# A change to a kernel

A Trainium2 kernel in raw Bass for eight cores. Each change is traced through the code before it is run; then its result is given, and at the end why.

## The inputs

From the reference program:

~~~python
D_MODEL = 1024
BATCH = 16
SEQ = 4096
DEPTH = 2
DEC_BATCH = 8
DEC_SEQ = 64
PAST_LEN = 4096
D_MIX = D_MODEL
POOL_WIDTH = D_MIX // 2
POOL_GROUPS = 4
POOL_GROUP_DIM = POOL_WIDTH // POOL_GROUPS
POOL_WINDOWS = (2, 4, 8, 16)
POOL_KEEP = max(POOL_WINDOWS) - 1
SGU_WIDTH = D_MIX - POOL_WIDTH
SGU_HEADS = 4
SGU_HEAD_DIM = SGU_WIDTH // SGU_HEADS
SGU_CHUNK = 128
D_IN = POOL_WIDTH + 2 * SGU_WIDTH
D_FF = 4 * D_MODEL
N_MOD = 6
EPS = 1e-6
def setup_inputs(seed: int = 0) -> dict:
    key = jax.random.key(seed)
    ks = jax.random.split(key, 20)
    f32 = jnp.float32
    nrm = lambda k, shape: jax.random.normal(k, shape, f32)
    return {
        "x_prompt": nrm(ks[0], (BATCH, SEQ, D_MODEL)),
        "x_sample": nrm(ks[1], (DEC_BATCH, DEC_SEQ, D_MODEL)),
        "state_pool": nrm(ks[2], (DEPTH, DEC_BATCH, POOL_KEEP, POOL_WIDTH)),
        "c_prompt": nrm(ks[3], (BATCH, D_MODEL)),
        "c_sample": nrm(ks[4], (DEC_BATCH, D_MODEL)),
        "w_ada": nrm(ks[5], (DEPTH, D_MODEL, N_MOD * D_MODEL)) * (0.5 * D_MODEL ** -0.5),
        "b_ada": nrm(ks[6], (DEPTH, N_MOD * D_MODEL)) * 0.02,
        "norm_mix_g": 1.0 + 0.05 * nrm(ks[7], (DEPTH, D_MODEL)),
        "w_in": nrm(ks[8], (DEPTH, D_MODEL, D_IN)) * D_MODEL ** -0.5,
        "w_pool": nrm(ks[9], (DEPTH, POOL_GROUPS, POOL_GROUP_DIM, POOL_GROUP_DIM)) * POOL_GROUP_DIM ** -0.5,
        "pool_scale": 1.0 + 0.1 * nrm(ks[10], (DEPTH, POOL_WIDTH)),
        "v_norm_g": 1.0 + 0.05 * nrm(ks[11], (DEPTH, SGU_WIDTH)),
        "v_norm_b": 0.02 * nrm(ks[12], (DEPTH, SGU_WIDTH)),
        "w_spatial": nrm(ks[13], (DEPTH, SGU_HEADS, SGU_CHUNK, SGU_CHUNK)) * SGU_CHUNK ** -0.5,
        "b_spatial": 1.0 + 0.1 * nrm(ks[14], (DEPTH, SGU_HEADS, SGU_CHUNK)),
        "w_out": nrm(ks[15], (DEPTH, D_MIX, D_MODEL)) * D_MIX ** -0.5,
        "norm_ffn_g": 1.0 + 0.05 * nrm(ks[16], (DEPTH, D_MODEL)),
        "w_ff1": nrm(ks[17], (DEPTH, D_MODEL, D_FF)) * D_MODEL ** -0.5,
        "w_ff2": nrm(ks[18], (DEPTH, D_FF, D_MODEL)) * D_FF ** -0.5,
        "final_norm_g": 1.0 + 0.05 * nrm(ks[19], (D_MODEL,)),
    }
~~~

## The kernel

This version passes the check below. Parts that the changes do not touch are left out, as marked.

~~~python
import numpy as np
from contextlib import ExitStack
import concourse.bass as bass
import concourse.mybir as mybir
from concourse.bass_utils import run_bass_kernel_spmd
F32 = mybir.dt.float32
BF16 = mybir.dt.bfloat16
AF = mybir.ActivationFunctionType
ALU = mybir.AluOpType
NCORES = 8
D = 1024
KD = 8
DEPTH = 2
SEQ = 4096
DEC = 64
NTOK = 2 * SEQ + DEC
TILE = 1024
TILEW = TILE + 64
SUB = 512
EPS = 1e-6
RING = 5
NTI = 8
NTL = NTI * DEPTH
NBANK = 8
NNF = 3
NRF = 2
POOL_W = (2, 4, 8, 16)
C_C = 0
C_BADA = 24
C_GMIX = 120
C_GFFN = 136
C_GFIN = 152
C_PSC = 160
C_GV = 168
C_BV = 176
C_INV = 184
NSMALL = 248
# ... lines 38 to 49 left out
        self.cn = min(128, self.n)
        self.nch = self.n // self.cn
def subs_of(ti):
    return [Sub(ti, s) for s in range(3 if ti == NTI - 1 else 2)]
# ... lines 54 to 71 left out
NORM_NO = {key: n for n, key in enumerate(norm_order())}
NORM_AT = list(norm_order())
H_NO = {key: n for n, key in enumerate(k for k in NORM_AT if k[2])}
def fin_no(i, s):
    if i // DEPTH == NTI - 1 and s:
        return 2 * (i // DEPTH) + 3 - s
    return 2 * (i // DEPTH) + s
def build_nc():
    nc = bass.Bass("TRN2", target_bir_lowering=False)
    dt_in = lambda n, s: nc.dram_tensor(n, s, F32, kind="ExternalInput").ap()
    dt_out = lambda n, s: nc.dram_tensor(n, s, F32, kind="ExternalOutput").ap()
# ... lines 83 to 99 left out
    wo_fold = nc.dram_tensor("wo_fold", [DEPTH, 2, 128, 4096], BF16).ap()
    with ExitStack() as es:
        sb = lambda n, s, d: es.enter_context(nc.sbuf_tensor(n, s, d))
        sem = lambda n: es.enter_context(nc.semaphore(n))
        xs = [sb("xs%d" % j, [128, KD, SUB], F32) for j in range(3)] + [sb("xs3", [128, KD, DEC], F32)]
        h = sb("h", [128, KD, TILEW], BF16)
        Z = sb("Z", [128, 16 * TILEW], BF16)
        hid = Z[:, :].rearrange("p (f t) -> p f t", f=16)
        yab = Z[:, 0:8 * TILEW].rearrange("p (k t) -> p k t", k=8)
        u_t = Z[:, 8 * TILEW:12 * TILEW].rearrange("p (k t) -> p k t", k=4)
        n_t = Z[:, 12 * TILEW:12 * TILEW + 2048].rearrange("p (c n) -> p c n", c=4)
# ... lines 111 to 116 left out
        sgu = sb("sgu", [128, SUB], F32)
# ... lines 118 to 130 left out
        mod = sb("mod", [128, DEPTH, 48, 3], F32)
        gm1 = sb("gm1", [128, DEPTH, KD, 3], F32)
        gm2 = sb("gm2", [128, DEPTH, KD, 3], F32)
        WT = sb("WT", [128, DEPTH * 4, 128], BF16)
        maskb = sb("maskb", [128, 128], BF16)
        Bt = sb("Bt", [128, DEPTH * 4, 128], F32)
# ... lines 137 to 142 left out
        ps = [es.enter_context(nc.psum_tensor("ps%d" % i, [128, 512], F32)) for i in range(8)]
        WTraw = Z[:, 3 * TILEW:3 * TILEW + 1024].rearrange("p (a t) -> p a t", t=128)
        bsr = [rf[l][:, :] for l in range(DEPTH)]
        bank_full = [sem("bank_full%d" % b) for b in range(NBANK)]
        bank_free = [sem("bank_free%d" % b) for b in range(NBANK)]
# ... lines 148 to 160 left out
        pad_done, pool_step, d_done, fix_step = sem("pad_done"), sem("pool_step"), sem("d_done"), sem("fix_step")
        pair_done, pair_step = sem("pair_done"), sem("pair_step")
        st_done, mv_done = sem("st_done"), sem("mv_done")
        sd_inv, shift_done = sem("sd_inv"), sem("shift_done")
        n_done, yb_done, hid_done = sem("n_done"), sem("yb_done"), sem("hid_done")
# ... lines 166 to 168 left out
        G = {}
        F1_NO = {}
        FREES = []
        SIDE_FREES = []
        FOLD_AT = {}
        def bank(key):
            G[key] = len(G)
            return G[key] % NBANK, G[key] // NBANK
        def on_side(l, j):
            return (l == 0 and j >= 4) or (l == 1 and j < 10)
        def f1_order(subs, fcs):
            for fc in fcs:
                yield subs[0], fc
            for fc in fcs:
                for sub in subs[1:]:
                    yield sub, fc
        def f2_order(subs, ms):
            for m in ms:
                yield subs[0], m
            for m in ms:
                for sub in subs[1:]:
                    yield sub, m
        def full(key):
            return bank_full[G[key] % NBANK], G[key] // NBANK + 1
        def evicted(key):
            return bank_free[G[key] % NBANK], G[key] // NBANK + 1
        def rows_in(sub, k):
            if sub.q == 1:
                return x_first[k // 2], 16
            return x_in[sub.xj][k // 2], 16 * (sub.q // 3 + (sub.xj != 1))
        def col(c):
            return smallp[:, c:c + 1]
        def sub_no(i, s):
            return 2 * i + s + (1 if i == NTL - 1 else 0)
        def chunks_before(i, s):
            n = 4 * (2 * i + min(s, 2))
            return n + (1 if i == NTL - 1 else 0)
        def tensor_program(e):
            count = {"block": 0, "side": 0, "f1": 0}
            def block_ready(kk):
                i = count["block"]
                count["block"] += 1
                e.wait_ge(ring_full[i % RING], 16 * (i // RING + 1))
                return ring[i % RING][:, :].rearrange("p (k n) -> p k n", k=kk)
            def block_freed(key):
                FREES.append(key)
            def side_ready():
                i = count["side"]
                count["side"] += 1
                e.wait_ge(side_full[i % 2], 16 * (i // 2 + 1))
                return side[i % 2].rearrange("p (k n) -> p k n", k=8)
            def bank_ready(key):
                b, nb = bank(key)
                if nb:
                    e.wait_ge(bank_free[b], nb)
                return b
            def spatial_bias(l):
                b = bank_ready(("bt", l))
                for hh in range(4):
                    ins = e.matmul(ps[b][:, hh * 128:(hh + 1) * 128], ones[:, :], WT[:, l * 4 + hh, :], start=True, stop=True)
                ins.then_inc(bank_full[b], 1)
            def ada_block(l, j):
                blk = side_ready() if on_side(l, j) else block_ready(8)
                b = bank_ready(("ada", l, j))
                for m in range(4):
                    for k in range(KD):
                        ins = e.matmul(ps[b][:, m * 3:m * 3 + 3], blk[:, k, m * 128:(m + 1) * 128], scb[:, k, :],
                                       start=k == 0, stop=k == KD - 1)
                ins.then_inc(bank_full[b], 1)
                if on_side(l, j):
                    SIDE_FREES.append(("ada", l, j))
                else:
                    block_freed(("ada", l, j))
            def stats(i, sub, which):
                n, no = sub.n, NORM_NO[(i, sub.s, which)]
                b = bank_ready(("st", i, sub.s, which))
                e.wait_ge(sum_step, 7 * (no + 1))
                e.matmul(ps[b][:, :n], ones[:, :], sums[no % 2][:, :n], start=True, stop=True).then_inc(bank_full[b], 1)
            def pool_in(i, sub, blk, gs=range(4)):
                for g in gs:
                    b = bank_ready(("a", i, sub.s, g))
                    for k in range(KD):
                        ins = e.matmul(ps[b][:, :sub.n], blk[:, k, g * 128:(g + 1) * 128], h[:, k, sub.c0:sub.c0 + sub.n],
                                       start=k == 0, stop=k == KD - 1)
                    ins.then_inc(bank_full[b], 1)
            def gate_u(i, sub, blk):
                for m in range(4):
                    b = bank_ready(("u", i, sub.s, m))
                    for k in range(KD):
                        ins = e.matmul(ps[b][:, :sub.n], blk[:, k, m * 128:(m + 1) * 128], h[:, k, sub.c0:sub.c0 + sub.n],
                                       start=k == 0, stop=k == KD - 1)
                    ins.then_inc(bank_full[b], 1)
            def gate_v(i, sub, blk, c):
                t = sub.c0 + c * sub.cn
                b = bank_ready(("v", i, sub.s, c))
                for k in range(KD):
                    if c == 0:
                        e.wait_ge(h_done, 8 * H_NO[(i, sub.s, 1)] + k + 1)
                    ins = e.matmul(ps[b][0:sub.cn, :], h[:, k, t:t + sub.cn], blk[:, k, :], start=k == 0, stop=k == KD - 1)
                ins.then_inc(bank_full[b], 1)
            def spatial(i, sub):
                l, cn = i % DEPTH, sub.cn
                e.wait_ge(n_done, chunks_before(i, sub.s) + sub.nch)
                for hh in range(4):
                    b = bank_ready(("sp", i, sub.s, hh))
                    for c in range(sub.nch):
                        ins = e.matmul(ps[b][:, c * cn:(c + 1) * cn], n_t[0:cn, c, hh * 128:(hh + 1) * 128],
                                       WT[0:cn, l * 4 + hh, 0:cn], start=True, stop=True)
                    ins.then_inc(bank_full[b], 1)
            def fold(l, half, blk):
                for g in range(4):
                    b = bank_ready(("wo", l, half, g))
                    e.matmul(ps[b][:, :], wpool[:, l * 4 + g, :], blk[:, g, :], start=True, stop=True).then_inc(bank_full[b], 1)
            def out_proj(i, sub, m, blk):
                if m == 0:
                    e.wait_ge(pair_done, sub_no(i, sub.s) + 1)
                    e.wait_ge(d_done, 3 * (sub_no(i, sub.s) + 1))
                    e.wait_ge(yb_done, 4 * (sub_no(i, sub.s) + 1))
                if i < DEPTH and m % 4 == 0:
                    for g in range(4):
                        e.wait_ge(*evicted(("wo", i, m // 4, g)))
                b = bank_ready(("o", i, sub.s, m))
                c = m % 4 * 128
                for k in range(KD):
                    ins = e.matmul(ps[b][:, :sub.n], blk[:, k, c:c + 128], yab[:, k, sub.c0:sub.c0 + sub.n],
                                   start=k == 0, stop=k == KD - 1)
                ins.then_inc(bank_full[b], 1)
            def ff_up(i, half, sub, fc, blk):
                b = bank_ready(("f1", i, half, sub.s, fc))
                F1_NO[(i, half, sub.s, fc)] = count["f1"]
                count["f1"] += 1
                c = fc % 4 * 128
                for k in range(KD):
                    if half == 0 and fc == 0:
                        e.wait_ge(h_done, 8 * H_NO[(i, sub.s, 2)] + k + 1)
                    ins = e.matmul(ps[b][:, :sub.n], blk[:, k, c:c + 128], h[:, k, sub.c0:sub.c0 + sub.n],
                                   start=k == 0, stop=k == KD - 1)
                ins.then_inc(bank_full[b], 1)
            def ff_down(i, half, sub, m, blk):
                if m == 0:
                    e.wait_ge(hid_done, F1_NO[(i, half, sub.s, 15)] + 1)
                b = bank_ready(("f2", i, half, sub.s, m))
                c = m % 2 * 128
                for fc in range(16):
                    ins = e.matmul(ps[b][:, :sub.n], blk[:, fc, c:c + 128], hid[:, fc, sub.c0:sub.c0 + sub.n],
                                   start=fc == 0, stop=fc == 15)
                ins.then_inc(bank_full[b], 1)
            e.wait_ge(ones_done, 1)
            e.wait_ge(scb_done, 1)
# ... lines 318 to 321 left out
            for i in range(NTL):
                ti, l = divmod(i, DEPTH)
                subs = subs_of(ti)
                A, B, C = subs[0], subs[1], (subs[2] if len(subs) > 2 else None)
# ... lines 326 to 336 left out
                if i == 0:
                    stats(i, B, 1)
                bU = block_ready(8)
                gate_u(i, A, bU)
                if i == 0:
                    ada_block(0, 4)
                for c in range(4):
                    gate_v(i, B, bV, c)
                if i == 0:
                    e.wait_ge(wt_done, 1)
                    for l1 in range(DEPTH):
                        spatial_bias(l1)
                if C:
                    stats(i, C, 1)
                spatial(i, A)
                pool_in(i, B, bA)
                bO = []
                if i < DEPTH:
                    e.wait_ge(wpool_done, 4 * DEPTH)
                    FOLD_AT[(l, 0)] = count["block"]
                    FOLD_AT[(l, 1)] = count["block"] + 1
                    bO.append(block_ready(8))
                    fold(l, 0, bO[0])
                gate_u(i, B, bU)
                if i == 0:
                    ada_block(0, 5)
                if C:
                    gate_v(i, C, bV, 0)
# ... lines 365 to 377 left out
                        bO.append(block_ready(8))
                        fold(l, 1, bO[1])
                    if i == 0 and m in (3, 5, 7):
                        ada_block(0, 6 + (m - 3) // 2)
                for m in range(8):
                    out_proj(i, B, m, bO[m // 4])
                    if i == 0 and m == 1:
                        ada_block(0, 9)
                    if m == 2:
                        stats(i, A, 2)
                    if C and m == 4:
                        spatial(i, C)
                if C:
                    for m in range(8):
                        out_proj(i, C, m, bO[m // 4])
                block_freed(("o", i, subs[-1].s, 3))
                block_freed(("o", i, subs[-1].s, 7))
                f1 = []
                for sub, fc in f1_order(subs, range(12)):
                    if sub is A and fc % 4 == 0:
                        f1.append(block_ready(8))
                    ff_up(i, 0, sub, fc, f1[fc // 4])
                    if sub is A and fc == 5:
                        stats(i, B, 2)
                    if C and sub is A and fc == 7:
                        stats(i, C, 2)
                for fb in range(3):
                    block_freed(("f1", i, 0, subs[-1].s, fb * 4 + 3))
                blk = block_ready(8)
                for sub, fc in f1_order(subs, range(12, 16)):
                    ff_up(i, 0, sub, fc, blk)
                block_freed(("f1", i, 0, subs[-1].s, 15))
                if i < DEPTH:
                    ada_block(l, 10)
                    ada_block(l, 11)
                for mb in range(4):
                    blk = block_ready(16)
# ... lines 415 to 454 left out
                    block_freed(("f2", i, 1, 1, mb * 2 + 1))
            stats(NTL - 1, B, 0)
        def scalar_program(e):
            count = {"nf": 0, "rf": 0, "sq": 0}
            def table(name):
                e.preload_act_table_set(name)
            def square(i, sub, which, k):
                n, no = sub.n, count["sq"]
                count["sq"] += 1
                if no >= 4:
                    e.wait_ge(sum_step, 7 * ((no - 4) // 8) + max(1, (no - 4) % 8))
                if which == 2:
                    e.wait_ge(*evicted(("o", i, sub.s, k)))
                elif which == 1 and i % DEPTH == 0:
                    if sub.sample:
                        e.wait_ge(x_s_in, 16)
                    else:
                        e.wait_ge(*rows_in(sub, k))
                else:
                    e.wait_ge(*evicted(("f2", i - which, 1, sub.s, k)))
                e.activation(out=sf[k % 4][:, :n], in_=xs[sub.xj][:, k, :n], func=AF.Square).then_inc(sq_done, 1)
            def root(i, sub, which):
                no, n = NORM_NO[(i, sub.s, which)], sub.n
                if no >= 2:
                    j, s, w = NORM_AT[no - 2]
                    if w:
                        e.wait_ge(nf_done, 8 * (H_NO[(j, s, w)] + 1))
                    else:
                        e.wait_ge(fin_done, 8 * (fin_no(j, s) + 1))
                key = ("st", i, sub.s, which)
                b, r = G[key] % NBANK, rs[no % 2]
                e.wait_ge(*full(key))
                e.activation(out=r[:, :n], in_=ps[b][:, :n], func=AF.Abs_reciprocal_sqrt, bias=EPS, scale=1.0 / D).then_inc(bank_free[b], 1)
            def affine(i, sub, which, k):
                l, n, no = i % DEPTH, sub.n, count["nf"]
                gm, j0 = (gm1, 0) if which == 1 else (gm2, 24)
                count["nf"] += 1
                if k == 0:
                    if i < DEPTH:
                        e.wait_ge(gm_done, 2 * l + which)
                        e.wait_ge(*evicted(("ada", l, j0 // 4 + 1)))
                        e.wait_ge(*evicted(("ada", l, j0 // 4)))
                    if which == 2:
                        e.wait_ge(*full(("u", i, sub.s, 3)))
                    elif i > 0 and not (sub.sample and i == NTL - 2):
                        e.wait_ge(*full(("f1", i - 1, 1, sub.s, 15)))
                e.wait_ge(nf_done, no + 1)
                e.activation(out=h[:, k, sub.c0:sub.c0 + n], in_=nf[no % NNF][:, :n], func=AF.Identity,
                             bias=mod[:, l, j0 + k, sub.b:sub.b + 1], scale=gm[:, l, k, sub.b:sub.b + 1]).then_inc(h_done, 1)
            def pool_in(i, sub, g):
                b = G[("a", i, sub.s, g)] % NBANK
                if g == 0:
                    e.wait_ge(halo_in, sub_no(i, sub.s) + 1)
                e.wait_ge(*full(("a", i, sub.s, g)))
                e.activation(out=a_sub[:, g, 32:32 + sub.n], in_=ps[b][:, :sub.n], func=AF.Identity).then_inc(bank_free[b], 1)
            def gate_u(i, sub):
                for m in range(4):
                    b = G[("u", i, sub.s, m)] % NBANK
                    e.wait_ge(*full(("u", i, sub.s, m)))
                    e.activation(out=u_t[:, m, sub.c0:sub.c0 + sub.n], in_=ps[b][:, :sub.n], func=AF.Gelu).then_inc(bank_free[b], 1)
            def gate_v(i, sub, c):
                if c == 0:
                    if sub_no(i, sub.s):
                        e.wait_ge(n_done, chunks_before(i, sub.s))
                    if i == NTL - 1 and sub.s == 0:
                        e.wait_ge(v_stored, 16)
                b = G[("v", i, sub.s, c)] % NBANK
                e.wait_ge(*full(("v", i, sub.s, c)))
                e.activation(out=vg[c][0:sub.cn, :], in_=ps[b][0:sub.cn, :], func=AF.Gelu).then_inc(bank_free[b], 1)
            def gate_root(i, sub):
                no = sub_no(i, sub.s)
                e.wait_ge(mv_done, chunks_before(i, sub.s) + sub.nch)
                e.activation(out=sd[0:sub.cn, 0:sub.nch], in_=mv[0:sub.cn, 0:sub.nch, 1], func=AF.Abs_reciprocal_sqrt,
                             bias=EPS).then_inc(sd_inv, 1)
            def fold(l, half):
                j = FOLD_AT[(l, half)] % RING
                for g in range(4):
                    key = ("wo", l, half, g)
                    b = G[key] % NBANK
                    e.wait_ge(*full(key))
                    e.activation(out=ring[j][:, g * 512:(g + 1) * 512], in_=ps[b][:, :], func=AF.Identity).then_inc(bank_free[b], 1)
            def gate_norm(i, sub):
                cn = sub.cn
                e.wait_ge(shift_done, sub_no(i, sub.s) + 1)
                if sub.s:
                    e.wait_ge(*full(("sp", i, sub.s - 1, 3)))
                for c in range(sub.nch):
                    e.activation(out=n_t[0:cn, c, :], in_=vg[c][0:cn, :], func=AF.Identity, bias=shift[0:cn, c:c + 1],
                                 scale=sd[0:cn, c:c + 1]).then_inc(n_done, 1)
            def ff_relu(i, half, sub, fc):
                no = count["rf"]
                count["rf"] += 1
                b = G[("f1", i, half, sub.s, fc)] % NBANK
                if no == 0:
                    e.wait_ge(bt_done, 4 * DEPTH)
                if no >= NRF:
                    e.wait_ge(hid_done, no - NRF + 1)
                e.wait_ge(*full(("f1", i, half, sub.s, fc)))
                e.activation(out=rf[no % NRF][:, :sub.n], in_=ps[b][:, :sub.n], func=AF.Relu).then_inc(bank_free[b], 1)
            table("silu_and_others")
            e.wait_ge(small_in, 16)
# ... lines 556 to 564 left out
            for i in range(NTL):
                ti, l = divmod(i, DEPTH)
                subs = subs_of(ti)
                A, B, C = subs[0], subs[1], (subs[2] if len(subs) > 2 else None)
# ... lines 569 to 611 left out
                    table("abs_reciprocal_sqrt_and_small")
                    affine(i, B, 1, 5)
                    pool_in(i, A, 0)
                    affine(i, B, 1, 6)
                    pool_in(i, A, 1)
                    affine(i, B, 1, 7)
                    gate_root(i, A)
                    pool_in(i, A, 2)
                    gate_norm(i, A)
                    pool_in(i, A, 3)
                table("gelu_and_others")
                gate_u(i, A)
                if C:
                    for k in range(KD):
                        square(i, C, 1, k)
                for c in range(4):
                    gate_v(i, B, c)
                table("abs_reciprocal_sqrt_and_small")
                if C:
                    root(i, C, 1)
                pool_in(i, B, 0)
                gate_root(i, B)
                pool_in(i, B, 1)
                gate_norm(i, B)
                pool_in(i, B, 2)
                pool_in(i, B, 3)
                if C:
                    for k in range(KD):
                        affine(i, C, 1, k)
                if i < DEPTH:
                    fold(l, 0)
                table("gelu_and_others")
                gate_u(i, B)
                if C:
                    gate_v(i, C, 0)
                    for g in range(4):
                        pool_in(i, C, g)
                    gate_u(i, C)
                table("abs_reciprocal_sqrt_and_small")
                if C:
                    gate_root(i, C)
                    gate_norm(i, C)
                if i < DEPTH:
                    fold(l, 1)
                for k in range(KD):
                    square(i, A, 2, k)
                root(i, A, 2)
                for k in range(KD):
                    affine(i, A, 2, k)
                for k in range(KD):
                    square(i, B, 2, k)
                if C:
                    for k in range(KD):
                        square(i, C, 2, k)
                for sub, fc in f1_order(subs, range(12)):
                    ff_relu(i, 0, sub, fc)
                    if sub is A and fc == 5:
                        root(i, B, 2)
                    if sub is A and 6 <= fc < 11:
                        for k in range(max(0, 2 * fc - 13), min(8, 2 * fc - 11)):
                            affine(i, B, 2, k)
                    if C and sub is A and fc == 7:
                        root(i, C, 2)
                    if C and sub is A and fc == 11:
                        for k in range(KD):
                            affine(i, C, 2, k)
                for sub, fc in f1_order(subs, range(12, 16)):
                    ff_relu(i, 0, sub, fc)
                if late:
                    last = Sub(ti - 1, 1)
                    for k in range(KD):
                        square(i - 1, last, 0, k)
                    root(i - 1, last, 0)
                ahead = l == 1 and ti + 1 < NTI
# ... lines 686 to 714 left out
        def vector_program(e):
            count = {"nf": 0, "fix": 0}
            def modulation(l, j):
                key = ("ada", l, j)
                b = G[key] % NBANK
                e.wait_ge(*full(key))
                c = C_BADA + l * 48 + j * 4
                e.tensor_tensor(out=mod[:, l, j * 4:j * 4 + 4, :], in0=ps[b][:, 0:12].rearrange("p (j b) -> p j b", b=3),
                                in1=smallp[:, c:c + 4].unsqueeze(2).to_broadcast([128, 4, 3]), op=ALU.add).then_inc(bank_free[b], 1)
            def norm_scale(l, which):
                gm, j0, c = (gm1, 8, C_GMIX + l * 8) if which == 1 else (gm2, 32, C_GFFN + l * 8)
                e.wait_ge(*evicted(("ada", l, j0 // 4)))
                e.wait_ge(*evicted(("ada", l, j0 // 4 + 1)))
                e.scalar_tensor_tensor(out=gm[:, l, :, :], in0=mod[:, l, j0:j0 + 8, :], scalar=1.0,
                                       in1=smallp[:, c:c + 8].unsqueeze(2).to_broadcast([128, 8, 3]), op0=ALU.add,
                                       op1=ALU.mult).then_inc(gm_done, 1)
            def sum_up(i, sub, which, k):
                if k == 0:
                    return
                n, no = sub.n, NORM_NO[(i, sub.s, which)]
                e.wait_ge(sq_done, 8 * no + k + 1)
                if no or k > 1:
                    e.wait_ge(sum_step, 7 * no + k - 1)
                if k == 7 and no >= 2:
                    j, s, w = NORM_AT[no - 2]
                    e.wait_ge(*full(("st", j, s, w)))
                e.tensor_tensor(out=(sums[no % 2] if k == 7 else acc)[:, :n], in0=(sf[0] if k == 1 else acc)[:, :n],
                                in1=sf[k % 4][:, :n], op=ALU.add).then_inc(sum_step, 1)
            def norm_rows(i, sub, which, k):
                n, no, f = sub.n, NORM_NO[(i, sub.s, which)], count["nf"]
                count["nf"] += 1
                e.wait_ge(*evicted(("st", i, sub.s, which)))
                if f >= NNF:
                    e.wait_ge(h_done, f - NNF + 1)
                e.tensor_tensor(out=nf[f % NNF][:, :n], in0=xs[sub.xj][:, k, :n], in1=rs[no % 2][:, :n],
                                op=ALU.mult).then_inc(nf_done, 1)
            def norm_final(i, sub, k):
                n, no, x = sub.n, NORM_NO[(i, sub.s, 0)], xs[sub.xj]
                e.wait_ge(*evicted(("st", i, sub.s, 0)))
                e.scalar_tensor_tensor(out=x[:, k, :n], in0=x[:, k, :n], scalar=col(C_GFIN + k), in1=rs[no % 2][:, :n],
                                       op0=ALU.mult, op1=ALU.mult).then_inc(fin_done, 1)
            def halo_before(i, sub):
                l, no = i % DEPTH, sub_no(i, sub.s)
                if no:
                    e.wait_ge(d_done, 3 * no)
                    e.wait_ge(pair_done, no)
                    e.wait_ge(halo_out, no)
                if sub.sample:
                    e.wait_ge(state_in, 16)
                    e.tensor_copy(out=a_sub[:, :, 16:32], in_=statein[:, l, :, :]).then_inc(halo_in, 1)
                elif sub.start:
                    e.memset(a_sub[:, :, 16:32], 0.0).then_inc(halo_in, 1)
                else:
                    e.tensor_copy(out=a_sub[:, :, 16:32], in_=halo[:, l, :, :]).then_inc(halo_in, 1)
            def halo_after(i, sub):
                l = i % DEPTH
                if sub.s == 0 and i // DEPTH == 4:
                    e.wait_ge(pool_stored[0][l], 16)
                keep = halo_s if sub.sample else halo
                e.tensor_copy(out=keep[:, l, :, :], in_=a_sub[:, :, sub.n + 16:sub.n + 32]).then_inc(halo_out, 1)
            def pooling(i, sub, g):
                n, w = sub.n, 16 + sub.n
                dd = yab[:, g, sub.c0:sub.c0 + n]
                row, fin, size = a_sub[:, g, :], (pa, pb)[g % 2], POOL_W[g]
                done = 3 * sub_no(i, sub.s) + g - 1
                e.wait_ge(*evicted(("a", i, sub.s, g)))
                if done:
                    e.wait_ge(d_done, done)
                else:
                    e.wait_ge(pad_done, 1)
                e.tensor_tensor_scan(fin[:, 0:w], row[:, 16:16 + w], row[:, 16 - size:16 + w - size], 0.0, ALU.add,
                                     ALU.subtract).then_inc(pool_step, 1)
                e.wait_ge(pool_step, done + 1)
                a = row[:, 16:16 + w]
                diff = e.scalar_tensor_tensor(out=dd, in0=fin[:, 16:w], scalar=1.0 / POOL_W[g], in1=a[:, 16:w],
                                              op0=ALU.mult, op1=ALU.subtract)
                if sub.start:
                    diff.then_inc(fix_step, 1)
                    e.tensor_tensor(out=fix16[:, 0:15], in0=fin[:, 16:31],
                                    in1=smallp[:, C_INV + g * 16:C_INV + g * 16 + 15], op=ALU.mult).then_inc(fix_step, 1)
                    count["fix"] += 2
                    e.wait_ge(fix_step, count["fix"])
                    e.tensor_tensor(out=dd[:, 0:15], in0=fix16[:, 0:15], in1=a[:, 16:31], op=ALU.subtract).then_inc(d_done, 1)
                else:
                    diff.then_inc(d_done, 1)
            def gate_stats(i, sub, c):
                cn, no = sub.cn, chunks_before(i, sub.s)
                e.wait_ge(*evicted(("v", i, sub.s, c)))
                e.bn_stats(st6[0:cn, c, :], vg[c][0:cn, :]).then_inc(st_done, 1)
                e.wait_ge(st_done, no + c + 1)
                e.bn_aggr(mv[0:cn, c, :], st6[0:cn, c, :]).then_inc(mv_done, 1)
            def gate_shift(i, sub):
                cn, no = sub.cn, sub_no(i, sub.s)
                e.wait_ge(sd_inv, no + 1)
                e.scalar_tensor_tensor(out=shift[0:cn, 0:sub.nch], in0=mv[0:cn, 0:sub.nch, 0], scalar=-1.0, in1=sd[0:cn, 0:sub.nch],
                                       op0=ALU.mult, op1=ALU.mult).then_inc(shift_done, 1)
            def gate_result(i, sub):
                l, cn = i % DEPTH, sub.cn
                e.wait_ge(n_done, chunks_before(i, sub.s) + 1)
                e.tensor_scalar(vg[0][0:cn, :], vg[0][0:cn, :], mv[0:cn, 0, 0:1], sd[0:cn, 0:1], ALU.subtract,
                                ALU.mult).then_inc(gb_step, 1)
                e.wait_ge(gb_step, 2 * l + 1)
                e.wait_ge(gb_loaded, 32 * (l + 1))
                e.tensor_tensor(out=vg[0][0:cn, :], in0=vg[0][0:cn, :], in1=pa[0:cn, 0:512], op=ALU.mult).then_inc(gb_step, 1)
                e.wait_ge(gb_step, 2 * l + 2)
                e.tensor_tensor(out=vg[0][0:cn, :], in0=vg[0][0:cn, :], in1=pb[0:cn, 0:512], op=ALU.add).then_inc(gb_done, 1)
            def spatial(i, sub, hh):
                l, n, cn, nch = i % DEPTH, sub.n, sub.cn, sub.nch
                b = G[("sp", i, sub.s, hh)] % NBANK
                done = 4 * sub_no(i, sub.s) + hh
                if done:
                    e.wait_ge(yb_done, done)
                e.wait_ge(*full(("sp", i, sub.s, hh)))
                e.scalar_tensor_tensor(out=sgu[:, :n].rearrange("p (c t) -> p c t", c=nch),
                                       in0=ps[b][:, :n].rearrange("p (c t) -> p c t", c=nch), scalar=col(C_GV + l * 4 + hh),
                                       in1=Bt[:, l * 4 + hh, 0:cn].unsqueeze(1).to_broadcast([128, nch, cn]),
                                       op0=ALU.mult, op1=ALU.add).then_inc(bank_free[b], 1)
                e.wait_ge(*evicted(("sp", i, sub.s, hh)))
                e.wait_ge(*evicted(("u", i, sub.s, hh)))
                e.tensor_tensor(out=yab[:, 4 + hh, sub.c0:sub.c0 + n], in0=sgu[:, :n], in1=u_t[:, hh, sub.c0:sub.c0 + n],
                                op=ALU.mult).then_inc(yb_done, 1)
            def residual(key, sub, m, gate):
                n, x, l = sub.n, xs[sub.xj], key[1] % DEPTH
                b = G[key] % NBANK
                if key[1] < DEPTH:
                    e.wait_ge(*evicted(("ada", l, (gate + m) // 4)))
                e.wait_ge(*full(key))
                e.scalar_tensor_tensor(out=x[:, m, :n], in0=ps[b][:, :n], scalar=mod[:, l, gate + m, sub.b:sub.b + 1],
                                       in1=x[:, m, :n], op0=ALU.mult, op1=ALU.add).then_inc(bank_free[b], 1)
            def mixed(i, sub, m):
                residual(("o", i, sub.s, m), sub, m, 16)
            def channel(i, half, sub, m):
                residual(("f2", i, half, sub.s, m), sub, m, 40)
            def ff_square(i, half, sub, fc):
                no = F1_NO[(i, half, sub.s, fc)]
                e.wait_ge(*evicted(("f1", i, half, sub.s, fc)))
                e.tensor_tensor(out=hid[:, fc, sub.c0:sub.c0 + sub.n], in0=rf[no % NRF][:, :sub.n], in1=rf[no % NRF][:, :sub.n],
                                op=ALU.mult).then_inc(hid_done, 1)
            def spatial_weights():
                e.wait_ge(wsp_in, 32)
                e.tensor_tensor(out=WT[:, :, :], in0=WTraw, in1=maskb[:, :].unsqueeze(1).to_broadcast([128, DEPTH * 4, 128]),
                                op=ALU.mult).then_inc(wt_done, 1)
            def spatial_bias(l):
                b = G[("bt", l)] % NBANK
                e.wait_ge(bs_in, 32)
                e.wait_ge(*full(("bt", l)))
                for hh in range(4):
                    e.scalar_tensor_tensor(out=Bt[:, l * 4 + hh, :], in0=ps[b][:, hh * 128:(hh + 1) * 128],
                                           scalar=col(C_BV + l * 4 + hh), in1=bsr[l][:, hh * 128:(hh + 1) * 128],
                                           op0=ALU.mult, op1=ALU.add).then_inc(bt_done, 1)
                e.wait_ge(bt_done, 4 * (l + 1))
                e.memset(fix16[:, :], 0.0).then_inc(bank_free[b], 1)
            e.memset(ones[:, :], 1.0).then_inc(ones_done, 1)
            e.memset(a_sub[:, :, 0:16], 0.0).then_inc(pad_done, 1)
# ... lines 869 to 877 left out
            for i in range(NTL):
                ti, l = divmod(i, DEPTH)
                subs = subs_of(ti)
                A, B, C = subs[0], subs[1], (subs[2] if len(subs) > 2 else None)
# ... lines 882 to 903 left out
                if i == 0:
                    spatial_weights()
                    e.wait_ge(wpool_in, 16)
                    for a in range(DEPTH * 4):
                        raw = wpraw[:, a // 4, a % 4 * 128:(a % 4 + 1) * 128]
                        if a % 4:
                            e.tensor_scalar(wpool[:, a, :], raw, col(C_PSC + a), None, ALU.mult).then_inc(wpool_done, 1)
                        else:
                            e.tensor_scalar(wpool[:, a, :], raw, col(C_PSC + a), 0.5, ALU.mult, ALU.mult).then_inc(wpool_done, 1)
                for g in range(1, 4):
                    pooling(i, A, g)
                halo_after(i, A)
                halo_before(i, B)
                if C:
                    for k in range(KD):
                        sum_up(i, C, 1, k)
                if i == 0:
                    modulation(0, 4)
                for c in range(4):
                    gate_stats(i, B, c)
                if i == 0:
                    spatial_bias(0)
                    spatial_bias(1)
                spatial(i, A, 0)
                spatial(i, A, 1)
                gate_shift(i, B)
                spatial(i, A, 2)
                spatial(i, A, 3)
                if C:
                    for k in range(KD):
                        norm_rows(i, C, 1, k)
                for g in range(1, 4):
                    pooling(i, B, g)
# ... lines 937 to 956 left out
                mixed(i, B, 0)
                if i == 0:
                    mixed(i, B, 1)
                    modulation(0, 9)
                    norm_scale(0, 2)
                for k in range(KD):
                    norm_rows(i, A, 2, k)
                    if k in (2, 4, 6) and (i > 0 or k > 2):
                        mixed(i, B, k // 2)
                mixed(i, B, 4)
                sum_up(i, B, 2, 1)
                if C:
                    for hh in range(4):
                        spatial(i, C, hh)
                for m in range(5, 8):
                    mixed(i, B, m)
                    sum_up(i, B, 2, m - 3)
                if C:
                    for m in range(8):
                        mixed(i, C, m)
                for k in range(5, 8):
                    sum_up(i, B, 2, k)
                if C:
                    for k in range(KD):
                        sum_up(i, C, 2, k)
                for sub, fc in f1_order(subs, range(12)):
                    if sub is A and 6 <= fc < 11:
                        for k in range(max(0, 2 * fc - 13), min(8, 2 * fc - 11)):
                            norm_rows(i, B, 2, k)
                    if C and sub is A and fc == 11:
                        for k in range(KD):
                            norm_rows(i, C, 2, k)
                    ff_square(i, 0, sub, fc)
                    if C and sub is A and fc == 11:
                        gate_result(i, C)
                for sub, fc in f1_order(subs, range(12, 16)):
                    ff_square(i, 0, sub, fc)
                if i < DEPTH:
                    modulation(l, 10)
                    modulation(l, 11)
                last = Sub(ti - 1, 1) if late else None
                for mb in range(4):
# ... lines 999 to 1063 left out
        def gpsimd_program(e):
            count = {"block": 0, "side": 0, "fix": 0}
            def load(src, kk):
                i = count["block"]
                count["block"] += 1
                if i >= RING:
                    key = FREES[i - RING]
                    e.wait_ge(*full(key))
                    if key[0] == "o" and key[1] < DEPTH:
                        e.wait_ge(fold_stored, 32 * key[1] + 32)
                e.dma_start(out=ring[i % RING][:, :].rearrange("p (k n) -> p k n", k=kk), in_=src).then_inc(ring_full[i % RING], 16)
            def pool_pair(i, sub):
                n = sub.n
                dd = yab[:, 0, sub.c0:sub.c0 + n]
                e.wait_ge(*evicted(("a", i, sub.s, 0)))
                diff = e.tensor_tensor(out=dd, in0=a_sub[:, 0, 31:31 + n], in1=a_sub[:, 0, 32:32 + n], op=ALU.subtract)
                if sub.start:
                    diff.then_inc(pair_step, 1)
                    count["fix"] += 1
                    e.wait_ge(pair_step, count["fix"])
                    e.memset(dd[:, 0:1], 0.0).then_inc(pair_done, 1)
                else:
                    diff.then_inc(pair_done, 1)
            def load_ada(l, j):
                if not on_side(l, j):
                    load_k(w_ada, l, j)
                    return
                i = count["side"]
                count["side"] += 1
                if i >= 2:
                    e.wait_ge(*full(SIDE_FREES[i - 2]))
                e.dma_start(out=side[i % 2].rearrange("p (k n) -> p k n", k=8),
                            in_=w_ada[l, j].rearrange("p (k n) -> p k n", k=8)).then_inc(side_full[i % 2], 16)
            def load_k(w, l, i):
                load(w[l, i].rearrange("p (k n) -> p k n", k=8), 8)
            def load_f2(l, half, mb):
                load(w_ff2[l, half, mb].rearrange("p (f n) -> p f n", f=16), 16)
# ... lines 1101 to 1164 left out
            def x_load(q, k):
                e.dma_start(out=xs[q % 3][:, 2 * k:2 * k + 2, :],
                            in_=x_p[:, q, 2 * k * SUB:(2 * k + 2) * SUB].rearrange("p (k t) -> p k t", k=2)).then_inc(x_in[q % 3][k], 16)
            def y_store(i, sub, k):
                e.wait_ge(fin_done, 8 * fin_no(i, sub.s) + k + 1)
                e.dma_start(out=y_fm[:, k, sub.g0:sub.g0 + sub.n], in_=xs[sub.xj][:, k, 0:sub.n]).then_inc(y_out[sub.xj][k], 16)
            def swap(i, sub):
                for k in range(KD):
                    y_store(i, sub, k)
                if sub.q + 3 < 2 * NTI:
                    for k in range(KD // 2):
                        e.wait_ge(y_out[sub.xj][2 * k], 16 * (sub.q // 3 + 1))
                        e.wait_ge(y_out[sub.xj][2 * k + 1], 16 * (sub.q // 3 + 1))
                        x_load(sub.q + 3, k)
            def pool_store(i, sub):
                l = i % DEPTH
                keep = halo_s if sub.sample else halo
                po = pool_out.rearrange("p (b l g c) -> p b l g c", b=3, l=DEPTH, g=4)[:, sub.b, l, :, :]
                e.wait_ge(halo_out, sub_no(i, sub.s) + 1)
                e.dma_start(out=po, in_=keep[:, l, :, :]).then_inc(pool_stored[sub.b][l], 16)
            def fold_store(l):
                for half in range(2):
                    for g in range(4):
                        e.wait_ge(*evicted(("wo", l, half, g)))
                    e.dma_start(out=wo_fold[l, half], in_=ring[FOLD_AT[(l, half)] % RING][:, :]).then_inc(fold_stored, 16)
# ... lines 1190 to 1235 left out
def _fm(v, nchunk):
    return np.ascontiguousarray(v.reshape(nchunk, 128).T)
def kernel(x_prompt, x_sample, state_pool, c_prompt, c_sample, w_ada, b_ada, norm_mix_g, w_in,
# ... lines 1239 to 1241 left out
    A = lambda a: np.ascontiguousarray(np.asarray(a, dtype=f32))
# ... lines 1243 to 1272 left out
        sp = shared_small.copy()
# ... lines 1274 to 1303 left out
~~~

## The check

Each version is built for the chip and then run in the instruction-level simulator with its race detector on. The run must end, and the outputs must be finite and agree with the reference within bounds. A version can fail by a data race, a semaphore race, a deadlock, NaN or inf, wrong values, a read of memory that it has not written, or a refusal by the build. The simulator fills memory that was never written with NaN and refuses most reads of bytes that still belong to an earlier tile. The race detector takes semaphore waits and drains, with what follows from them, as order. Queue order serves between TensorE's matmuls and transposes, except in the row-tile case below; on another engine it does not order a compute instruction's write after an earlier compute instruction's read, whatever the distance. It also counts as data races, when nothing orders them, two engines on one PSUM bank and 32-partition quadrant, reads included; two matmuls from different row tiles of one tiling mode into one bank and quadrant; and two Pool instructions in which different Q7 cores both read or both write the same 16 partitions, the cores being counted from each operand's start partition. A wait on an engine's compute instruction covers its earlier compute instructions. Most reads of SBUF or PSUM bytes last written under another tensor's name are refused, padding included.

## Change 1, to the kernel above

~~~diff
--- before.py
+++ after.py
@@ -269,6 +269,13 @@
             def spatial(i, sub):
                 l, cn = i % DEPTH, sub.cn
                 e.wait_ge(n_done, chunks_before(i, sub.s) + sub.nch)
+                if sub.sample:
+                    b = bank_ready(("sp", i, sub.s, 0))
+                    for hh in range(4):
+                        ins = e.matmul(ps[b][:, hh * cn:(hh + 1) * cn], n_t[0:cn, 0, hh * 128:(hh + 1) * 128],
+                                       WT[0:cn, l * 4 + hh, 0:cn], start=True, stop=True)
+                    ins.then_inc(bank_full[b], 1)
+                    return
                 for hh in range(4):
                     b = bank_ready(("sp", i, sub.s, hh))
                     for c in range(sub.nch):
@@ -292,6 +299,17 @@
                 for k in range(KD):
                     ins = e.matmul(ps[b][:, :sub.n], blk[:, k, c:c + 128], yab[:, k, sub.c0:sub.c0 + sub.n],
                                    start=k == 0, stop=k == KD - 1)
+                ins.then_inc(bank_full[b], 1)
+            def out_sample(i, sub, bO):
+                e.wait_ge(pair_done, sub_no(i, sub.s) + 1)
+                e.wait_ge(d_done, 3 * (sub_no(i, sub.s) + 1))
+                e.wait_ge(yb_done, 4 * (sub_no(i, sub.s) + 1))
+                b = bank_ready(("o", i, sub.s, 0))
+                for m in range(8):
+                    c = m % 4 * 128
+                    for k in range(KD):
+                        ins = e.matmul(ps[b][:, m * sub.n:(m + 1) * sub.n], bO[m // 4][:, k, c:c + 128],
+                                       yab[:, k, sub.c0:sub.c0 + sub.n], start=k == 0, stop=k == KD - 1)
                 ins.then_inc(bank_full[b], 1)
             def ff_up(i, half, sub, fc, blk):
                 b = bank_ready(("f1", i, half, sub.s, fc))
@@ -346,10 +364,10 @@
                     e.wait_ge(wt_done, 1)
                     for l1 in range(DEPTH):
                         spatial_bias(l1)
+                spatial(i, A)
+                pool_in(i, B, bA)
                 if C:
                     stats(i, C, 1)
-                spatial(i, A)
-                pool_in(i, B, bA)
                 bO = []
                 if i < DEPTH:
                     e.wait_ge(wpool_done, 4 * DEPTH)
@@ -387,11 +405,8 @@
                         stats(i, A, 2)
                     if C and m == 4:
                         spatial(i, C)
-                if C:
-                    for m in range(8):
-                        out_proj(i, C, m, bO[m // 4])
-                block_freed(("o", i, subs[-1].s, 3))
-                block_freed(("o", i, subs[-1].s, 7))
+                block_freed(("o", i, 2, 0) if C else ("o", i, 1, 3))
+                block_freed(("o", i, 2, 0) if C else ("o", i, 1, 7))
                 f1 = []
                 for sub, fc in f1_order(subs, range(12)):
                     if sub is A and fc % 4 == 0:
@@ -399,7 +414,9 @@
                     ff_up(i, 0, sub, fc, f1[fc // 4])
                     if sub is A and fc == 5:
                         stats(i, B, 2)
-                    if C and sub is A and fc == 7:
+                    if C and sub is A and fc == 3:
+                        out_sample(i, C, bO)
+                    if C and sub is A and fc == 9:
                         stats(i, C, 2)
                 for fb in range(3):
                     block_freed(("f1", i, 0, subs[-1].s, fb * 4 + 3))
@@ -464,7 +481,7 @@
                 if no >= 4:
                     e.wait_ge(sum_step, 7 * ((no - 4) // 8) + max(1, (no - 4) % 8))
                 if which == 2:
-                    e.wait_ge(*evicted(("o", i, sub.s, k)))
+                    e.wait_ge(*evicted(("o", i, sub.s, 0 if sub.sample else k)))
                 elif which == 1 and i % DEPTH == 0:
                     if sub.sample:
                         e.wait_ge(x_s_in, 16)
@@ -621,14 +638,12 @@
                     pool_in(i, A, 3)
                 table("gelu_and_others")
                 gate_u(i, A)
-                if C:
-                    for k in range(KD):
-                        square(i, C, 1, k)
                 for c in range(4):
                     gate_v(i, B, c)
+                if C:
+                    for k in range(KD):
+                        square(i, C, 1, k)
                 table("abs_reciprocal_sqrt_and_small")
-                if C:
-                    root(i, C, 1)
                 pool_in(i, B, 0)
                 gate_root(i, B)
                 pool_in(i, B, 1)
@@ -636,6 +651,7 @@
                 pool_in(i, B, 2)
                 pool_in(i, B, 3)
                 if C:
+                    root(i, C, 1)
                     for k in range(KD):
                         affine(i, C, 1, k)
                 if i < DEPTH:
@@ -660,9 +676,6 @@
                     affine(i, A, 2, k)
                 for k in range(KD):
                     square(i, B, 2, k)
-                if C:
-                    for k in range(KD):
-                        square(i, C, 2, k)
                 for sub, fc in f1_order(subs, range(12)):
                     ff_relu(i, 0, sub, fc)
                     if sub is A and fc == 5:
@@ -670,7 +683,10 @@
                     if sub is A and 6 <= fc < 11:
                         for k in range(max(0, 2 * fc - 13), min(8, 2 * fc - 11)):
                             affine(i, B, 2, k)
-                    if C and sub is A and fc == 7:
+                    if C and sub is A and fc == 6:
+                        for k in range(KD):
+                            square(i, C, 2, k)
+                    if C and sub is A and fc == 9:
                         root(i, C, 2)
                     if C and sub is A and fc == 11:
                         for k in range(KD):
@@ -833,6 +849,30 @@
                 e.wait_ge(*evicted(("u", i, sub.s, hh)))
                 e.tensor_tensor(out=yab[:, 4 + hh, sub.c0:sub.c0 + n], in0=sgu[:, :n], in1=u_t[:, hh, sub.c0:sub.c0 + n],
                                 op=ALU.mult).then_inc(yb_done, 1)
+            def spatial_sample(i, sub):
+                l, n = i % DEPTH, sub.n
+                key = ("sp", i, sub.s, 0)
+                b = G[key] % NBANK
+                e.wait_ge(yb_done, 4 * sub_no(i, sub.s))
+                e.wait_ge(*full(key))
+                for hh in range(4):
+                    ins = e.scalar_tensor_tensor(out=sgu[:, hh * n:(hh + 1) * n], in0=ps[b][:, hh * n:(hh + 1) * n],
+                                                 scalar=col(C_GV + l * 4 + hh), in1=Bt[:, l * 4 + hh, 0:n], op0=ALU.mult, op1=ALU.add)
+                ins.then_inc(bank_free[b], 1)
+                e.wait_ge(*evicted(key))
+                for hh in range(4):
+                    e.wait_ge(*evicted(("u", i, sub.s, hh)))
+                    e.tensor_tensor(out=yab[:, 4 + hh, sub.c0:sub.c0 + n], in0=sgu[:, hh * n:(hh + 1) * n],
+                                    in1=u_t[:, hh, sub.c0:sub.c0 + n], op=ALU.mult).then_inc(yb_done, 1)
+            def mixed_sample(i, sub):
+                n, x, l = sub.n, xs[sub.xj], i % DEPTH
+                key = ("o", i, sub.s, 0)
+                b = G[key] % NBANK
+                e.wait_ge(*full(key))
+                for m in range(8):
+                    ins = e.scalar_tensor_tensor(out=x[:, m, :n], in0=ps[b][:, m * n:(m + 1) * n],
+                                                 scalar=mod[:, l, 16 + m, sub.b:sub.b + 1], in1=x[:, m, :n], op0=ALU.mult, op1=ALU.add)
+                ins.then_inc(bank_free[b], 1)
             def residual(key, sub, m, gate):
                 n, x, l = sub.n, xs[sub.xj], key[1] % DEPTH
                 b = G[key] % NBANK
@@ -914,13 +954,13 @@
                     pooling(i, A, g)
                 halo_after(i, A)
                 halo_before(i, B)
-                if C:
-                    for k in range(KD):
-                        sum_up(i, C, 1, k)
                 if i == 0:
                     modulation(0, 4)
                 for c in range(4):
                     gate_stats(i, B, c)
+                if C:
+                    for k in range(KD):
+                        sum_up(i, C, 1, k)
                 if i == 0:
                     spatial_bias(0)
                     spatial_bias(1)
@@ -966,23 +1006,21 @@
                 mixed(i, B, 4)
                 sum_up(i, B, 2, 1)
                 if C:
-                    for hh in range(4):
-                        spatial(i, C, hh)
+                    spatial_sample(i, C)
                 for m in range(5, 8):
                     mixed(i, B, m)
                     sum_up(i, B, 2, m - 3)
-                if C:
-                    for m in range(8):
-                        mixed(i, C, m)
                 for k in range(5, 8):
                     sum_up(i, B, 2, k)
-                if C:
-                    for k in range(KD):
-                        sum_up(i, C, 2, k)
                 for sub, fc in f1_order(subs, range(12)):
                     if sub is A and 6 <= fc < 11:
                         for k in range(max(0, 2 * fc - 13), min(8, 2 * fc - 11)):
                             norm_rows(i, B, 2, k)
+                    if C and sub is A and fc == 4:
+                        mixed_sample(i, C)
+                    if C and sub is A and fc == 8:
+                        for k in range(KD):
+                            sum_up(i, C, 2, k)
                     if C and sub is A and fc == 11:
                         for k in range(KD):
                             norm_rows(i, C, 2, k)
~~~

### Trace

1. The diff, in order.
 - PE `spatial`: a sample branch puts four 64-column products into one bank under key ("sp", i, 2, 0).
 - PE `out_sample`: new; eight groups of 64 columns in one bank, key ("o", i, 2, 0).
 - PE body: `stats(i, C, 1)` moves behind `pool_in(i, B, bA)`.
 - PE body: the `out_proj` loop for C goes; two `block_freed` keys change; `out_sample` follows fc 3; `stats(i, C, 2)` moves from fc 7 to fc 9.
 - ACT: `square` waits on key 0 for the sample; the C squares and root of norm 1 move later; the C squares of norm 2 move into the loop at fc 6, the root to fc 9.
 - DVE: `spatial_sample` and `mixed_sample` are new; `sum_up(i, C, 1, k)` moves behind `gate_stats`; `mixed_sample` goes to fc 4 and `sum_up(i, C, 2, k)` to fc 8.

2. When does any of this run? `subs_of` gives three subs only at ti = 7, so C exists at i = 14 and 15. Earlier trips keep their order; with C None the `block_freed` keys are ("o", i, 1, 3) and ("o", i, 1, 7), as before.

3. PSUM in `spatial`. Columns hh*64 to hh*64+63, four blocks, 256 of 512. Each product is one matmul with `start=True, stop=True`. Does a later start harm an earlier block? The Trainium skill's PSUM page says a first matmul clears bits over the bank, not data, and nothing accumulates here. All operands start at partition 0, so there is one row tile. The increment sits on the last matmul, and PE completes in order. Closed.

4. `out_sample`. Eight groups of 64 fp32 columns make 512, exactly 2 KiB. Group m finishes its eight k before group m+1 starts, so a clear never falls inside an open group. Waits on `pair_done`, `d_done` and `yb_done` cover all yab rows.

5. Could `ff_square` on A fc 0 to 3 overwrite yab of C before it is read? `hid` row fc of A covers columns 0 to 511, while C's yab is columns 1024 to 1087 of the same rows of stride 1088: disjoint. n_t occupies elements 12*1088 to 12*1088+2047, rows 12 and 13 of `hid`, whose A writes come at fc 12 and 13, far behind `spatial(i, C)`, which preceded the out products of B. No overlap.

6. Ring. The order in a trip ends U, O0, O1, f1_0, f1_1, f1_2, f1_3. With five slots f1_3 takes O0's slot and waits for `full(("o", i, 2, 0))`; f1_0 to f1_2 replace earlier blocks. `out_sample` runs after fc 3, before f1_3 is asked for. The load's `key[1] < DEPTH` test is false at 14. No cycle there.

7. Norm 1 of C. ACT squares C after `gate_v(i, B, c)`; square k = 4 waits for the DVE sum of k = 1, which stands directly after `gate_stats` of B, and those need only evictions already ahead on ACT. PE `stats` follows `pool_in` of B and ACT `root` follows ACT `pool_in` of B, the same order. `norm_rows(i, C, 1, k)` on DVE stands behind `gate_shift(i, B)`, which `gate_norm(i, B)` needs before the root. That agrees.

8. `spatial_sample`: sgu is 256 of 512 columns; `yb_done` ≥ 4*sub_no orders its reuse; `evicted(key)` orders the four writes before the reads; the u waits are kept. Four `yb_done` increments match the expected 4*(sub_no+1). `mixed_sample` follows `full(key)`, with one `bank_free` on its last instruction. A remaining key ("sp", i, 2, 3) is not referenced in the printed lines: `gate_norm` for C asks for ("sp", i, 1, 3).

9. Norm 2 of C in the FFN loop, A part, i = 14. ACT order by fc:
 - fc 5: relu 5, `root(i, B, 2)`.
 - fc 6: relu 6, affine B k = 0, then eight squares of C.
 - fc 7: relu 7, affine B k = 1, 2.
 DVE order:
 - fc 4: `mixed_sample`, ff_square 4; fc 5: ff_square 5.
 - fc 6: norm_rows B 0, ff_square 6.
 - fc 7: norm_rows B 1, 2, ff_square 7.
 - fc 8: norm_rows B 3, 4, then `sum_up(i, C, 2, k)`.

10. Can all eight squares issue at fc 6? With N norms squared before, C's square k has no = 8N + k. For k = 0 to 3 the wait is 7(N-1) + 4 + k, at most 7N; B's sums were finished before the loop, so these pass. For k = 4 the line `e.wait_ge(sum_step, 7 * ((no - 4) // 8) + max(1, (no - 4) % 8))` gives 7N + max(1, 0) = 7N + 1. That is the increment of C's own `sum_up` with k = 1, the read that frees sf[0].

11. Can another `sum_up` supply it? Each norm yields seven increments against eight squares, and `sum_up` waits `sq_done` ≥ 8*no + k + 1, so no later norm's sum can run ahead of its squares. The value therefore stays at 7N until the DVE reaches C's sums at fc 8, independently of the left-out `norm_order`.

12. Does the DVE get there? `ff_square(i, 0, A, 7)` precedes it and waits `evicted(("f1", i, 0, 0, 7))`. That bank is freed only by ACT's relu for fc 7, which is queued behind square k = 4 on ACT. So ACT waits for DVE's sum at fc 8, and DVE waits for ACT's relu at fc 7. Neither has another producer. The cycle is closed.

13. Is it broken by timing? Both queues are in program order, and neither wait can be met otherwise. PE also stops, since `stats(i, C, 2)` needs those sums. The old code had all C squares before the loop with the sums likewise before it, which matched.

14. Weighing: steps 3 to 8 left no race or build fault in the printed lines, and the stall of step 12 is certain on every schedule, in the first trip with a sample sub. The forecast is that the simulator stops at i = 14, with ACT at the fifth square of C and DVE at `ff_square` fc 7.

Verdict before the run: it deadlocks (chance of passing: 3 in 100).

### Result

The version deadlocked.

~~~text
DeadlockException: Deadlock detected!
simulate(): machine quiescent with 5 timeline(s) still parked — deadlock:
  Core 0: DVE waits for ACT, ACT waits for DVE.
  Core 0: DVE is stuck at I-44593 (EventSemaphore, just before kernel.py:891): bank_free6 (Sem114) is 274 and must be >= 275. ACT I-34941 (Activation, kernel.py:570) would add 1, but comes 14 instructions after I-34927, where ACT is stuck; 43 more instructions would add to it.
  Core 0: ACT is stuck at I-34927 (EventSemaphore, just before kernel.py:492): sum_step (Sem185) is 518 and must be >= 519. DVE I-44603 (TensorTensor, kernel.py:757) would add 1, but comes 10 instructions after I-44593, where DVE is stuck; 76 more instructions would add to it.
  Core 0: PE is stuck at I-24039 (EventSemaphore, just before kernel.py:246): sum_step (Sem185) is 518 and must be >= 525. DVE I-44603 (TensorTensor, kernel.py:757) would add 1, but comes 10 instructions after I-44593, where DVE is stuck; 76 more instructions would add to it.
  Core 0: PL is stuck at I-46638 (EventSemaphore, just before kernel.py:1112): bank_full3 (Sem103) is 275 and must be >= 277. PE I-24058 (Matmult, kernel.py:322) would add 1, but comes 19 instructions after I-24039, where PE is stuck; 43 more instructions would add to it.
  Core 0: SP is stuck at I-47118 (EventSemaphore, just before kernel.py:1245): gb_done (Sem206) is 0 and must be >= 1. DVE I-44670 (TensorTensor, kernel.py:836) would add 1, but comes 77 instructions after I-44593, where DVE is stuck; 1 more instruction would add to it.
~~~

## Trying a fix

Step 12 found it. DVE at bank_free6 >= 275 is `ff_square` fc 7 awaiting ACT's relu; ACT at sum_step >= 519 is C's fifth square, with 518 = 7*74 from step 10. C's sums must precede `ff_square` fc 7; changing `fc == 8` supplies that.

~~~diff
--- before.py
+++ after.py
@@ -1019,5 +1019,5 @@
                     if C and sub is A and fc == 4:
                         mixed_sample(i, C)
-                    if C and sub is A and fc == 8:
+                    if C and sub is A and fc == 7:
                         for k in range(KD):
                             sum_up(i, C, 2, k)
~~~

At fc 7 the sums stand behind `ff_square` fc 6 and B's rows 1 and 2, whose relu and A affines are ahead of C's squares on ACT. Each later square then finds its sum. PE's `stats(i, C, 2)` after fc 9 and ACT's root agree. Counts and slots stay equal. The risk is a race the stall hid, in the packed sample banks or in trip 15, where the same order repeats; none shows in the printed lines. Chance of passing: 88 in 100.

The patched version passed the check.

The run confirms that the stall is gone and that trips 14 and 15, with the packed sample banks, pass the race and value checks; it was not run on a chip. The patch cures the fault and adds no wait. It keeps all moves of the change except the place of C's sums: `ff_square` 7 now stands behind them on DVE. Moving C's squares on ACT to `fc == 7` would do too, by the printed order.

## Why change 1 failed

Each engine's queue runs in order, so a cycle closes when the next increment that each of two waits needs stands behind the other engine's blocked wait. The four `sf` buffers set that bound here. Before the change, C's squares and sums both stood ahead of the loop. The Trainium skill's page on hangs names unsatisfiable waits as a cause, so a chip would hang too (not run).

The trace in hindsight. The trace's forecast was right, and for the real cause. Step 12, resting on the order in step 9 and the count in step 10, decided it.

Two steps are false. Step 5: "`spatial(i, C)`, which preceded the out products of B". It is issued after `out_proj(i, B, 4)`, inside that loop, so five of the eight come before it. It still precedes fc 12, so the closing holds. Step 6: "The order in a trip ends U, O0, O1, f1_0, f1_1, f1_2, f1_3." The trip goes on: after `f1_3` the printed loop `for mb in range(4)` takes further blocks with `block_ready(16)`. The slot of f1_3 and its wait are as the step says, so its closing holds.

Step 5 also takes C's columns 1024 to 1087 from the left-out `Sub`. The message bears out steps 10 to 13, PE's stop included: PE needs 525 = 7·75. The patched version, differing in one line, supports the closings of steps 3 to 8 in the simulator only.

To carry over. When work is moved among the waits of two in-order engines, write out both queues, with the waits that buffer reuse sets, here by the four `sf` buffers. A wait may need an instruction queued behind a wait of the partner, as long as the partner's wait does not in turn need, directly or through other engines, an instruction queued behind the first wait.
